# A change to a kernel

A Trainium2 kernel in Tile. Each change is traced through the code before it is run; then its result is given, and at the end why.

## The inputs

From the reference program:

~~~python
D_MODEL = 1024
BATCH = 1
SEQ = 512
DEPTH = 2
GRID_W = 64
CTX_LEN = 256
HEAD_DIM = 64
GROUP_WIDTH = D_MODEL // 4
MIX_WIDTH = 4 * GROUP_WIDTH
S5_WIDTH = GROUP_WIDTH
S5_CH = 16
S5_GROUPS = S5_WIDTH // S5_CH
S5_STATE = 64
NA_HEADS = GROUP_WIDTH // HEAD_DIM
NA_KR = 8
NA_KC = 16
GQA_Q_HEADS = GROUP_WIDTH // HEAD_DIM
GQA_KV_HEADS = max(GQA_Q_HEADS // 2, 1)
GQA_GROUP = GQA_Q_HEADS // GQA_KV_HEADS
GQA_BLOCK = 128
LRU_WIDTH = GROUP_WIDTH
LRU_BLOCKS = GROUP_WIDTH // HEAD_DIM
LRU_BLOCK_DIM = LRU_WIDTH // LRU_BLOCKS
LRU_CONV = 4
LRU_C = 8.0
D_FF = ((8 * D_MODEL // 3 + 127) // 128) * 128
FFN_RES = 0.5
ROPE_BASE = 10000.0
EPS = 1e-6
N_MOD = 9
IN_SPLITS = (S5_WIDTH,
             NA_HEADS * HEAD_DIM, NA_HEADS * HEAD_DIM, NA_HEADS * HEAD_DIM,
             GQA_Q_HEADS * HEAD_DIM, GQA_KV_HEADS * HEAD_DIM, GQA_KV_HEADS * HEAD_DIM,
             LRU_WIDTH, LRU_WIDTH)
IN_COLS = sum(IN_SPLITS)
~~~

The reference program's inputs, by name, type and shape:

~~~text
x: float32 [1, 512, 1024]
c: float32 [1, 1024]
ctx: float32 [1, 256, 1024]
c_ctx: float32 [1024]
w_ada: float32 [2, 1024, 9216]
b_ada: float32 [2, 9216]
g_ffn1: float32 [2, 1024]
w_ffn1_in: float32 [2, 1024, 5632]
w_ffn1_out: float32 [2, 2816, 1024]
g_mix: float32 [2, 1024]
w_in: float32 [2, 1024, 2048]
w_out: float32 [2, 1024, 1024]
s5_lambda_re: float32 [2, 2, 16, 64]
s5_lambda_im: float32 [2, 2, 16, 64]
s5_log_step: float32 [2, 2, 16]
s5_b_re: float32 [2, 2, 16, 64, 16]
s5_b_im: float32 [2, 2, 16, 64, 16]
s5_c_re: float32 [2, 2, 16, 16, 64]
s5_c_im: float32 [2, 2, 16, 16, 64]
s5_d: float32 [2, 256]
s5_w_glu: float32 [2, 256, 256]
na_rpb: float32 [2, 4, 15, 31]
gqa_q_norm: float32 [2, 64]
gqa_k_norm: float32 [2, 64]
lru_conv_w: float32 [2, 4, 256]
lru_conv_b: float32 [2, 256]
lru_w_a: float32 [2, 2, 4, 64, 64]
lru_b_a: float32 [2, 2, 256]
lru_w_x: float32 [2, 2, 4, 64, 64]
lru_b_x: float32 [2, 2, 256]
lru_lambda: float32 [2, 2, 256]
g_ffn2: float32 [2, 1024]
w_ffn2_in: float32 [2, 1024, 5632]
w_ffn2_out: float32 [2, 2816, 1024]
g_final: float32 [1024]
~~~

## The kernel

This version passes the check below. Parts that the changes do not touch are left out, as marked.

~~~python
import math
from contextlib import ExitStack, contextmanager
import numpy as np
import concourse.bass as bass
import concourse.tile as tile
from concourse import mybir
from concourse._compat import with_exitstack
F32 = mybir.dt.float32
F32R = mybir.dt.float32r
AF = mybir.ActivationFunctionType
ALU = mybir.AluOpType
P = 128
D = 1024
NT = D // P
TL = 512
TC = 256
TT = TL + TC
DFF = 2816
NFF = DFF // P
EPS = 1e-6
SLOTS = {"e": 8, "l": 12, "z": 5, "g": 16}
LOG2E = 1.0 / math.log(2.0)
LN2_1 = 0.693359375
LN2_2 = math.log(2.0) - LN2_1
ROUND = 12582912.0
# ... lines 26 to 31 stand in the diff
        self.ctx = ctx
        ent = ctx.enter_context
        self.const = ent(tc.tile_pool(name="const", bufs=1))
        self.small = ent(tc.tile_pool(name="small", bufs=4))
        self.wraw = ent(tc.tile_pool(name="wraw", bufs=3))
        self.wb = ent(tc.tile_pool(name="wb", bufs=2))
        self.psb = ent(tc.tile_pool(name="psb", bufs=2, space=bass.MemoryType.PSUM))
        self.psm = ent(tc.tile_pool(name="psm", bufs=2, space=bass.MemoryType.PSUM))
        self.pool = ent(tc.tile_pool(name="p", bufs=1))
        self.dram = ent(tc.tile_pool(name="dram", bufs=1, space=bass.MemoryType.DRAM))
        self.uid = 0
        self.pin = tc.keep_in_program_order
    def t(self, tag, dt=F32):
        return self.pool.tile([P, TT + 2], dt, name=self.nm(tag), tag=tag, bufs=SLOTS[tag])
    def bank(self, name, tag="psm"):
        return self.psm.tile([P, 512], F32, name=self.nm(name), tag=tag)
    def nm(self, s):
        self.uid += 1
        return f"{s}_{self.uid}"
    def setup(self):
        nc, c = self.nc, self.const
        self.ident = c.tile([P, P], F32, name="ident")
# ... lines 54 to 58 left out
        self.R = c.tile([P, TT], F32, name="R")
# ... lines 60 to 74 left out
        scale = [self.ada_first(1024 + 256 * c) for c in range(4)]
        raws = []
        for c in range(4):
            scale[c][0]()
            raws.append(self.load_rows(c))
# ... lines 80 to 89 stand in the diff
            for i in range(2):
                self.transpose_rows(raws[c], i)
        quarter(0)
        w = [self.wsplit(raw, NT, 0) for raw in self.first]
        self.first = [(self.psb.tile([P, 1024], F32, name=self.nm("pi"), tag="psb"), x) for x in w]
        for c in range(4):
            for j in (2 * c, 2 * c + 1):
                self.hg_tile(j, 0, None, gs, TT)
            if c < 3:
                quarter(c + 1)
# ... lines 100 to 118 stand in the diff
        for part in (self.FIRST, self.REST):
            self.load_vectors(1, part)
        for t, s in ((self.cos, "k_cos"), (self.sin, "k_sin"), (self.perm, "k_perm"), (self.bones, "k_bones")):
            nc.sync.dma_start(t, self.A[s])
    def load_rpb(self):
# ... lines 124 to 128 left out
        nc.sync.dma_start(self.rpb[0:64].unsqueeze(0), z)
        nc.sync.dma_start(self.rpb[64 + m:128 + m].unsqueeze(0), z)
        nc.sync.dma_start(self.rpb[64:64 + m].unsqueeze(0), self.A["na_rpb"].rearrange("l h a b -> (l h a b)").unsqueeze(0))
# ... lines 132 to 134 left out
    def load_vectors(self, l, names=None):
        nc, A = self.nc, self.A
        pk = self.small.tile([P, TT], F32, name=self.nm("pack"), tag="sq", bufs=2)[:, :P]
# ... lines 138 to 156 left out
        ps = self.bank("pv", "pst")
        nc.tensor.transpose(ps[:, :n - r0], pk[:n - r0, :], self.ident[:n - r0, :n - r0])
        nc.vector.tensor_copy(self.cols[l][:, r0:n], ps[:, :n - r0])
        if l == 2:
# ... lines 161 to 165 left out
            self.sel = self.const.tile([P, 2], F32, name="sel")
# ... lines 167 to 173 left out
    def load_rows(self, c):
        cols = slice(256 * c, 256 * c + 256)
        x, ctx = self.A["x"][0][:, cols], self.A["ctx"][0][:, cols]
        raw = [self.t("g")[:, :TT].rearrange("p (t c) -> p t c", t=3) for _ in range(2)]
        for dst, src in ((raw[0], x[0:384]), (raw[1][:, 0:1], x[384:512]), (raw[1][:, 1:3], ctx)):
            self.nc.sync.dma_start(dst, src.rearrange("(t p) c -> p t c", p=P))
        return raw
    def transpose_rows(self, raw, i):
        nc = self.nc
        h = self.t("e")
        for k, (a, b, tag) in enumerate(((0, 4, "psm"), (4, 6, "pst"))):
            ps = self.bank("px", tag)[:, :(b - a) * P]
            for t in range(a, b):
                self.pin(nc.tensor.transpose(ps[:, (t - a) * P:(t - a + 1) * P], raw[t // 3][:, t % 3, i * P:(i + 1) * P], self.ident))
            self.pin((nc.vector.tensor_copy if k else nc.scalar.copy)(h[:, a * P:b * P], ps))
        self.h.append(h)
    def park(self):
        self.hd = self.dram.tile([NT, P, TT], F32, name=self.nm("hd"))
        for j in range(NT):
            self.nc.sync.dma_start(self.hd[j], self.h[j][:, :TT])
# ... lines 194 to 200 stand in the diff
            src = self.A["w_ada"][0, :, c0:c0 + 256].rearrange("(k p) c -> p k c", p=P)
            for a, b in ((0, 3), (3, 6), (6, 8)):
# ... lines 203 to 219 stand in the diff
        bias = self.col(l, "b_ada", c, n).rearrange("p (q b) -> p q b", b=parts[0].shape[2]).unsqueeze(3).to_broadcast(list(out.shape))
        for i, x in enumerate(parts):
            then(self.nc.vector.tensor_tensor(out, x, out if i else bias, ALU.add))
    def ada_steps(self, l, q, ring=None):
        nc = self.nc
        acc = []
        def rows(k0):
            raw = (ring() if ring else self.wraw).tile([P, 4, 512], F32, name=self.nm("wa"), tag="wraw")
            nc.sync.dma_start(raw, self.A["w_ada"][l, k0 * P:(k0 + 4) * P, q * 512:(q + 1) * 512].rearrange("(k p) c -> p k c", p=P))
            for k in range(4):
                for r in range(2):
                    s = self.s2[:, k0 + k, r:r + 1]
                    if k0 + k == 0:
                        acc.append(self.small.tile([P, TT], F32, name=self.nm("acc"), tag="sq", bufs=2)[:, :512])
                        nc.vector.tensor_scalar_mul(acc[r], raw[:, k], s)
                    else:
                        nc.vector.scalar_tensor_tensor(acc[r], raw[:, k], s, acc[r], ALU.mult, ALU.add)
            if k0:
                done()
        def done():
            ps, arow = self.bank("pa")[:, :256], self.t("z")[:, :256]
            for i in range(4):
                nc.tensor.matmul(ps[32 * i:32 * i + 32], lhsT=self.ones.to_broadcast([P, 32]), rhs=acc[i // 2][:, i % 2 * 256:i % 2 * 256 + 256],
                                 start=True, stop=True)
            nc.scalar.copy(arow, ps)
            pt = self.bank("pt", "pst")[:, :256]
            for b in range(2):
                nc.tensor.transpose(pt[:, b * P:(b + 1) * P], arow[:, b * P:(b + 1) * P], self.ident)
            self.ada_add(l, 4 * q, [pt.rearrange("p (b r h x) -> p h b r x", b=2, r=2, h=2)[:, :, :, :, 0]])
        return [lambda k=k: rows(k) for k in (0, 4)]
    def gain_scale(self, l, gname, mi):
        gs = self.small.tile([P, NT, 2], F32, name=self.nm("gs"), tag="gs", bufs=2)
        g = self.col(l, gname, 0, 8).unsqueeze(2).to_broadcast([P, NT, 2])
        self.nc.vector.scalar_tensor_tensor(gs, self.mods[l][:, 8 * mi:8 * mi + 8, :], 1.0, g, ALU.add, ALU.mult)
        return gs
    def gate(self, l, mi, f):
        gt = self.small.tile([P, NT, 2], F32, name=self.nm("gt"), tag="gt", bufs=2)
        self.nc.vector.tensor_scalar_mul(gt, self.mods[l][:, 8 * mi:8 * mi + 8, :], f)
# ... lines 258 to 268 stand in the diff
            self.hg = []
        h, lo = self.t("g", F32R), self.t("g", F32R)
        self.hg.append((h, lo))
        if mi is not None:
            self.hg_shift(j, l, mi)
        for a, b, i in self.segs(nt):
            then = self.pin if mi is None else lambda i: i
            then(nc.scalar.activation(h[:, 2 + a:2 + b], self.h[j][:, a:b], AF.Copy, scale=gs[:, j, i:i + 1]))
            then(nc.vector.scalar_tensor_tensor(lo[:, 2 + a:2 + b], self.h[j][:, a:b], gs[:, j, i:i + 1],
                                                h[:, 2 + a:2 + b].bitcast(F32), ALU.mult, ALU.subtract))
        if mi is not None:
            self.sq_tile(j, nt)
    def sq_tile(self, j, nt, eng=None):
# ... lines 282 to 284 left out
        else:
            sq = self.small.tile([P, TT], F32, name=self.nm("sq"), tag="sq", bufs=2)
            nc.scalar.square(sq[:, :nt], self.h[j][:, :nt])
            (eng or nc.gpsimd).tensor_add(self.ssq[:, :nt], self.ssq[:, :nt], sq[:, :nt])
    def exp_small(self, pool, out, x, then=lambda i: i):
        V, sh = self.nc.vector, list(out.shape)
        k, r, p = (pool.tile(sh, F32, name=self.nm(t), tag=t + str(sh[1]), bufs=1) for t in ("ex_k", "ex_r", "ex_p"))
        i = pool.tile(sh, mybir.dt.int32, name=self.nm("ex_i"), tag="ex_i" + str(sh[1]), bufs=1)
        then(V.tensor_scalar(r, x, -104.0, 89.0, ALU.max, ALU.min))
        V.tensor_scalar(k, r, LOG2E, ROUND, ALU.mult, ALU.add)
        V.tensor_scalar_add(k, k, -ROUND)
        V.tensor_scalar_max(k, k, -127.0)
        for c in (LN2_1, LN2_2):
            V.scalar_tensor_tensor(r, k, -c, r, ALU.mult, ALU.add)
        V.tensor_scalar(p, r, 1.0 / 5040, 1.0 / 720, ALU.mult, ALU.add)
        for c in (1.0 / 120, 1.0 / 24, 1.0 / 6, 0.5, 1.0, 1.0):
            V.tensor_mul(p, p, r)
            V.tensor_scalar_add(p, p, c)
        V.tensor_scalar(i, k, 127.0, 8388608.0, ALU.add, ALU.mult)
# ... lines 304 to 311 stand in the diff
        V.tensor_scalar(t.bitcast(I32), v.bitcast(I32), 1, None, ALU.logical_shift_right)
        V.tensor_scalar(r.bitcast(I32), t.bitcast(I32), -1.0, 1597463007.0, ALU.mult, ALU.add)
        for _ in range(3):
            V.scalar_tensor_tensor(t, r, -0.5, r, ALU.mult, ALU.mult)
            V.tensor_mul(t, t, v)
            V.scalar_tensor_tensor(r, t, 1.5, r, ALU.add, ALU.mult)
    def rms_factor(self, nt):
        nc = self.nc
        n = nt // P
        ps = self.bank("pr", "pst")
        for i in range(n):
            nc.tensor.matmul(ps[:, i:i + 1], lhsT=self.ssq[:, i * P:(i + 1) * P], rhs=self.ones, start=True, stop=True)
        r = self.small.tile([P, 8], F32, name=self.nm("r6"), tag="r6")
        self.rsqrt(r[:, :n], ps[:, :n], 1.0 / D)
        for b in range(0, n, 4):
            m = min(4, n - b)
            pb = self.bank("pb", "pst")
            for i in range(m):
                nc.tensor.matmul(pb[:, i * P:(i + 1) * P], lhsT=r[:, b + i:b + i + 1].to_broadcast([P, P]), rhs=self.ident,
                                 start=True, stop=True)
            nc.scalar.copy(self.R[:, b * P:(b + m) * P], pb[:, :m * P])
    def wload(self, src, k0, kn, c0, cn=256, pool=None):
        raw = (pool or self.wraw).tile([P, kn, cn], F32, name=self.nm("wr"), tag="wraw")
        self.nc.sync.dma_start(raw, src[k0 * P:(k0 + kn) * P, c0:c0 + cn].rearrange("(k p) c -> p k c", p=P))
        return raw
    def wsplit(self, raw, kn, o):
        nc = self.nc
        hi = self.wb.tile([P, 8, P], F32R, name=self.nm("wh"), tag="wh")
        lo = self.wb.tile([P, 8, P], F32R, name=self.nm("wl"), tag="wl")
# ... lines 341 to 343 left out
    def mm(self, chunks, w, xs, kn, k0=0, k1=None, then=lambda i: i):
        nc = self.nc
        hi, lo = w
        for k in range(k0, k1 or kn):
            xh, xl = xs(k)
            for i, (wt, xt) in enumerate(((hi, xl), (lo, xh), (hi, xh))):
                for dst, (a, b) in chunks:
                    then(nc.tensor.matmul(dst, lhsT=wt[:, k, :], rhs=xt[:, a:b], start=(k == 0 and i == 0),
                                          stop=(k == kn - 1 and i == 2)))
    def hgx(self, k):
        return self.hg[k]
    def in_tile(self, w, nt):
        ps = self.psb.tile([P, 1024], F32, name=self.nm("pi"), tag="psb")
        self.mm(self.in_chunks(ps, nt), w, self.hgx, NT)
        return ps
    def in_chunks(self, ps, nt):
        return (ps[:, 254:512], (0, 258)), (ps[:, 512:256 + nt], (258, nt + 2))
    def ffn(self, l, w_in, w_out, gate, nt, finish, hooks=(), late=None, ring=None):
        nc, tc = self.nc, self.tc
        hooks = list(hooks)
        raws = {}
        def pair(f):
            if f >= NFF:
                return
# ... lines 368 to 386 stand in the diff
                    parts = ((0, 256, pb[:, 256:512]), (256, nt, pc[:, :nt - 256]))
# ... lines 388 to 404 stand in the diff
            nc.gpsimd.tensor_sub(ul[:, :nt], tb[:, :nt], uh[:, :nt].bitcast(F32))
            return uh, ul
        u = {0: ff_in(0)}
        f0 = 0
        for gi, fn in enumerate(FF):
            for f in range(f0, f0 + fn):
                if f + 1 < NFF:
                    u[f + 1] = ff_in(f + 1)
                if f == f0 + fn - 1:
                    raw = self.wload(w_out, f0, fn, 0, pool=ring)
# ... lines 415 to 419 left out
            if last and not finish:
                self.last_group(w_out, f0, fn, raw, ring, u, gate)
                continue
            for j in range(NT):
                if j and j % 2 == 0:
                    raw = self.wload(w_out, f0, fn, j * P, pool=ring)
# ... lines 426 to 440 left out
    def last_group(self, w_out, f0, fn, raw, ring, u, gate):
# ... lines 442 to 444 left out
        for j in range(NT):
            if j and j % 2 == 0:
                raw = self.wload(w_out, f0, fn, j * P, pool=ring)
# ... lines 448 to 461 left out
    def split_kept(self, raw, kn, j):
        nc = self.nc
        o = j % 2 * P
        if j < 2 or j > 5:
# ... lines 466 to 468 left out
            hi, lo = (w[:, :, o:o + P] for w in self.pair)
        else:
            hi, lo = (self.t("g", F32R)[:, :kn * P].rearrange("p (k c) -> p k c", k=kn) for _ in range(2))
        src = raw[:, :, o:o + P]
# ... lines 473 to 477 left out
        sq = self.ssq[:, c]
        if j:
            sq = self.small.tile([P, TT], F32, name=self.nm("sq"), tag="sq", bufs=2)[:, c]
# ... lines 481 to 483 left out
        self.sq = sq
# ... lines 485 to 492 left out
        ps = self.bank("pf", "pst")
# ... lines 494 to 498 left out
    def sums(self, hf, c):
        nc = self.nc
        ps = self.bank("pr", "psm")
        for i in range(2):
            for k, t in enumerate((self.ssq[:, c], self.sq)[:hf + 1]):
                nc.tensor.matmul(ps[:, i:i + 1], lhsT=t[:, i * P:(i + 1) * P], rhs=self.ones, start=(k == 0), stop=(k == hf))
        self.r = self.small.tile([P, 8], F32, name=self.nm("r6"), tag="r6")
        self.rsqrt(self.r[:, :2], ps[:, :2], 1.0 / D)
    def final(self, hf):
        nc = self.nc
        for i in range(2):
            for b in range(2):
                t, o = self.tok[2 * hf + i][b], (2 * hf + i) * P
                if (i + b) % 2:
                    nc.scalar.activation(t, t, AF.Copy, scale=self.r[:, i:i + 1])
# ... lines 514 to 516 left out
LOG2PI = 1.0 / (2.0 * math.pi)
PI_1 = 6.28125
PI_2 = 0.0019340515136718750
PI_3 = 2.0 * math.pi - PI_1 - PI_2
NC5 = 95
AHEAD = 2000
GLU_AT = 8
UNITS = (3, 1)
SPLIT_AT = 3
# ... lines 526 to 535 stand in the diff
        self.parts = {}
    def t(self, tag, dt=F32, w=TT):
        return self.n.t(tag, dt)[:, :w]
    def psb(self, name):
        return self.n.psb.tile([P, 1024], F32, name=self.n.nm(name), tag="psb")
    def small_t(self, w, tag, bufs=6):
        return self.n.small.tile([P, w], F32, name=self.n.nm(tag), tag=tag, bufs=bufs)
    def unit_t(self, tag, bufs=3):
        return self.X.tile([P, TT], F32, name=self.n.nm(tag), tag=tag, bufs=bufs)
    def run(self, w_in, w_out, gate, finish):
        n, nt = self.n, self.ntq
        self.w_in = w_in
        n.park()
        side = self.beside()
        for i, (jt, m, tag, way) in enumerate(self.TILES):
            if i % 2 == 0:
                with self.tc.high_priority(offset=AHEAD):
                    raw = n.wload(self.w_in, 0, NT, (jt - jt % 2) * P)
            with self.tc.high_priority(offset=AHEAD):
                w = n.wsplit(raw, NT, (i % 2) * P)
# ... lines 556 to 558 left out
        for _ in self.units:
# ... lines 560 to 562 left out
    def scratch(self, name):
        if hasattr(self, "X"):
            self.held.__exit__(None, None, None)
        if name:
            self.held = self.tc.tile_pool(name=self.n.nm(name), bufs=1, reuse_waits="tile")
# ... lines 568 to 574 left out
        self.units = self.attention()
# ... lines 576 to 583 left out
    def evac(self, ps, nt, tag, way):
        n, nc = self.n, self.nc
        with self.tc.high_priority(offset=AHEAD):
            bc = n.small.tile([P, 2], F32, name=n.nm("bc"), tag="bc")
# ... lines 588 to 599 left out
    def split(self, src, nt, tag="l", slow=False):
        nc = self.nc
        hi, lo = self.t("l", F32R), self.t(tag, F32R)
# ... lines 603 to 608 left out
    def lru(self):
# ... lines 610 to 627 left out
        for ct in range(2):
# ... lines 629 to 636 left out
            st = []
# ... lines 638 to 670 left out
    def lru_gate(self):
        nc, nt = self.nc, self.ntq
        for ct in range(2):
# ... lines 674 to 676 left out
            self.Y[6 + ct] = y
    def softplus_neg(self, o, lam):
        nc, n = self.nc, self.n
        ab, y, z, z2, s = (self.small_t(4, x, 1) for x in ("sp_ab", "sp_y", "sp_z", "sp_z2", "sp_s"))
        nc.vector.tensor_scalar(ab, lam, -1.0, None, ALU.mult)
        nc.vector.tensor_max(ab, ab, lam)
        nc.vector.tensor_scalar_mul(ab, ab, -1.0)
        n.exp_small(n.small, y, ab)
# ... lines 685 to 690 left out
            nc.vector.tensor_mul(s, s, z2)
            nc.vector.tensor_scalar_add(s, s, 1.0 / k)
        nc.vector.tensor_mul(s, s, z)
        nc.vector.tensor_scalar_mul(s, s, 16.0)
        nc.vector.tensor_scalar(o, lam, -1.0, 0.0, ALU.mult, ALU.max)
# ... lines 696 to 703 stand in the diff
        if bias is None:
# ... lines 705 to 715 stand in the diff
        todo, at = [], {}
        for prep, units in [self.gqa(0), self.gqa(1), self.na(0), self.na(1)]:
            for i, f in enumerate(prep):
                at.setdefault(max(len(todo) - len(prep) + i, 0), []).append(f)
            todo += units
# ... lines 721 to 736 stand in the diff
        out = []
        m = len(units)
        for u, (score, blocks, vs) in enumerate(units):
            def first(u=u, score=score):
                if u == 0:
                    st["sm"] = self.small_t(8, "sm", 3)
                st[u] = score(st["sm"][:, u:u + 1])
            def second(u=u, blocks=blocks):
                p = st[u]
# ... lines 746 to 752 stand in the diff
                    st["o"] = self.n.bank("po")
# ... lines 754 to 761 stand in the diff
        return out
    def part_of(self, o, u):
        a, c = u % 2 * 64, u // 2 * P
        return o[a:a + 64, c:c + P]
    def factors(self, sm, m):
# ... lines 767 to 769 left out
        ps = n.bank("py", "pst")
        for u in range(m):
            nc.tensor.matmul(self.part_of(ps, u), lhsT=rs[:, u:u + 1].to_broadcast([P, 64]), rhs=n.ident, start=True, stop=True)
        f = self.t("e", w=512)[:, :64 * m]
        nc.scalar.copy(f, ps[:, :64 * m])
        return f
    def ctx_units(self, qs, ks, vs, y, r=lambda qi, hh: -1.0):
        nc = self.nc
        units = []
        for u in range(4):
            qi, hh = u // 2, u % 2
            def score(acc, qi=qi, hh=hh):
                ps = self.psb("pc")
                self.scores(ps[:, :TC], qs(hh)[:, TL + qi * P:TL + (qi + 1) * P], ks(hh), TL, TT)
                p = self.unit_t("P")
                self.softmax(p[:, :TC], ps[:, :TC], acc, r=r(qi, hh))
                return p
            units.append((score, 2, lambda i, hh=hh: vs(i, hh)))
        return self.group(units, lambda o, r: nc.vector.tensor_mul(y()[:, TL:TT], o[:, :TC], r[:, :TC]))
    def gqa_norm(self):
        n, nc = self.n, self.nc
        self.gts = [self.out[k] for k in (8, 9, 10)]
        self.nts = (self.ntq, self.ntq, TT)
# ... lines 793 to 818 stand in the diff
        for a, b, _ in n.segs(TT):
            pb = n.bank("pb", "pst")
            for o in range(a, b, P):
                nc.tensor.matmul(pb[:, o - a:o - a + P], lhsT=self.rx[:, o:o + P], rhs=n.ident, start=True, stop=True)
            nc.vector.scalar_tensor_tensor(src[:, a:b], src[:, a:b], n.col(self.l, "qk", 1), pb[:, :b - a], ALU.mult, ALU.mult)
    def gqa_turn(self):
        n, nc = self.n, self.nc
        for src in self.gts:
            pr = n.bank("pr", "pst")
# ... lines 828 to 832 left out
    def stack_q(self, src, nt, scale=1.0, tag="g"):
        nc, out = self.nc, []
        for hh in range(2):
            a, b = 64 * hh, 64 - 64 * hh
            q = self.n.t(tag, F32R)
            nc.scalar.activation(q[a:a + 64, :nt], src[a:a + 64, :nt], AF.Copy, scale=scale)
# ... lines 839 to 842 left out
    def stack_k(self, src, hh, tag="g"):
        nc = self.nc
        a, b = 64 * hh, 64 - 64 * hh
        kh, kl = self.n.t(tag, F32R), self.n.t(tag, F32R)
# ... lines 847 to 851 left out
    def stack_ks(self, src):
        nc = self.nc
        kh, kl, kh2, kl2 = (self.n.t("g", F32R) for _ in range(4))
# ... lines 855 to 860 left out
        return (kh, kl), (kh2, kl2)
    def gqa(self, kv):
        n, nc, nt = self.n, self.nc, self.ntq
        keep = {}
        tag = "g" if kv else "e"
        def keys():
            keep["k"] = self.stack_k(self.gts[2], kv, tag)
            self.Y[4 + kv] = self.t("l")
        def queries():
            keep["q"] = self.stack_q(self.gts[kv], nt, tag=tag)
        def v(kt, hh=0):
            return self.gv[:, kt * P + kv * 64:kt * P + kv * 64 + 64]
        units = []
        for u in range(8):
            qi, hh = u // 2, u % 2
            def score(acc, qi=qi, hh=hh):
                ps = self.psb("ps")
# ... lines 878 to 890 stand in the diff
    def na_gather(self, head):
        nc, d = self.nc, self.n.rpb
        g = self.t("e")
        rows = g[:, :384].rearrange("(c r) x -> r c x", r=8)
        for rq in range(8):
            src = bass.AP(d.tensor, d.offset + 64 + ((self.l * 4 + head) * 15 + 7 - rq) * 31 - 16, [[1, 16], [31, 8], [1, 48]])
            nc.sync.dma_start(rows[rq].rearrange("c (k m) -> c k m", k=8), src)
        return g[:, :384].rearrange("p (k m) -> p k m", k=8)
    def na_bias(self, gs, v):
        G = self.nc.gpsimd
        bt = [self.t("e", w=512) for _ in range(2)]
        m0 = (16, 8, 0)[v]
        for hh in range(2):
            G.memset(bt[hh][:, 256:512], 0.0)
            G.tensor_add(bt[hh][:, :256].rearrange("p (m k) -> p m k", k=8), gs[hh][:, :, m0:m0 + 32].rearrange("p k m -> p m k"),
                         self.mask[:, v * 256:v * 256 + 256].rearrange("p (m k) -> p m k", k=8))
        return bt
    def na(self, ht):
        n, nc, nt = self.n, self.nc, self.ntq
# ... lines 910 to 927 left out
        units = []
        for u in range(8):
            qi, hh = u // 2, u % 2
# ... lines 931 to 934 left out
                ps = self.psb("ps")[:, :512]
# ... lines 936 to 948 left out
        todo = self.group(units, done)
        if self.need_ctx:
            todo = mixed(todo, self.ctx_units(lambda hh: keep["q"][hh], lambda hh: keep["k"][hh], lambda i, hh: v_at(7 + i, hh), y))
# ... lines 952 to 963 left out
    def s5(self):
# ... lines 965 to 970 left out
        def first(pr):
            g0 = 2 * pr
            U, T = x([P, 2, P], "U", 2), x([P, 2, P], "T", 2)
            for g in range(2):
                nc.sync.dma_start(U[:, g, :], self.ud[g0 + g].rearrange("h s c -> s h c"))
            nc.sync.dma_start(T, co.td[:, g0:g0 + 2])
            Gs, Ws = [], []
            for d in range(2):
                W, tab = x([P, 2, 2, P], "W", 4), x([P, 2, 2 * NC5], "tab", 4)
                nc.sync.dma_start(W, co.wd[:, 8 * d + pr])
                nc.sync.dma_start(tab, co.tab[:, 8 * d + pr])
                C, S = tab[:, 0], tab[:, 1]
                px = n.bank("px")
                for g in range(2):
                    nc.tensor.matmul(px[:, g * NC5:(g + 1) * NC5], lhsT=W[:, 0, g], rhs=U[:, g, 33 * d:33 * d + NC5],
                                     start=True, stop=True)
                pv = px[:, :2 * NC5]
                tz = self.t("z")
                t1, t2, z = (tz[:, i * 2 * NC5:(i + 1) * 2 * NC5] for i in range(3))
                V.tensor_mul(t1, pv, C)
                V.tensor_mul(t2[0:64], pv[64:128], S[64:128])
                V.tensor_mul(t2[64:128], pv[0:64], S[0:64])
                V.tensor_add(t1, t1, t2)
                w = (lambda y: y) if d == 0 else rev
                for g in range(2):
                    c = slice(g * NC5, (g + 1) * NC5)
                    rho = co.rho[:, 16 * d + g0 + g:16 * d + g0 + g + 1].to_broadcast([P, NC5])
                    V.tensor_tensor_scan(w(z[:, c]), rho, w(t1[:, c]), 0.0, ALU.mult, ALU.add)
                V.tensor_mul(t2[0:64], z[64:128], S[64:128])
                V.tensor_mul(t2[64:128], z[0:64], S[0:64])
                G.tensor_mul(z, z, C)
                G.tensor_sub(z, z, t2)
                Gs.append(z)
                Ws.append(W)
            return g0, U, T, Gs, Ws
        def second(g0, U, T, Gs, Ws):
# ... lines 1007 to 1016 left out
            Y = x([P, 2, 96], "Y", 2)
# ... lines 1018 to 1032 left out
    def s5_glu(self):
        n, nc, l, nt = self.n, self.nc, self.l, self.ntq
        nch = nt // 8
        ys, parts = [], []
# ... lines 1037 to 1044 left out
        raw = n.wload(self.A["s5_w_glu"][l], 0, 2, 0)
# ... lines 1046 to 1055 left out
        self.parts[k] = self.split(self.Y[k], self.ntq, "l" if k in (4, 5, 2) else "z", k in self.ORDER[:4])
    def out_proj(self, w_out, gate, finish):
        n, nt = self.n, self.ntq
        for k in self.ORDER[4:]:
            self.part(k)
        for j in range(NT):
            if j % 2 == 0:
                raw = n.wload(w_out, 0, NT, j * P)
            hi, lo = n.wsplit(raw, NT, (j % 2) * P)
# ... lines 1065 to 1075 left out
def mixed(units, more):
    for i in range(0, len(more), 2):
        at = MIX_AT + 2 * i
# ... lines 1079 to 1081 left out
    (p, (st, cnt)) = [list(x) for x in ap.ap]
    return bass.AP(ap.tensor, ap.offset + (cnt - 1) * st, [p, [-st, cnt]])
def by_columns(ap, way):
    st = [list(x) for x in ap.ap]
# ... lines 1086 to 1104 left out
    for v, (c0, w0) in enumerate(((0, 0), (16, 8), (48, 32))):
# ... lines 1106 to 1121 left out
class S5Coef:
    def __init__(self, net, l):
        self.n, self.l = net, l
        self.nc, self.tc, self.A = net.nc, net.tc, net.A
        d = net.dram
        self.wd = d.tile([P, 16, 2, 2, P], F32, name=f"s5w{l}")
        self.tab = d.tile([P, 16, 2, 2 * NC5], F32, name=f"s5tab{l}")
        self.kk = d.tile([16, 16, 240], F32, name=f"s5k{l}")
        self.td = d.tile([P, 16, P], F32, name=f"s5td{l}")
    def steps(self):
        pool = lambda x: self.tc.tile_pool(name=self.n.nm(x), bufs=1, reuse_waits="tile")
        def first():
            self.pa, self.pw = pool("s5a"), pool("s5b")
            self.Z, self.W = self.pa.__enter__(), self.pw.__enter__()
            self.base()
        def second():
# ... lines 1138 to 1145 left out
        st = [first, second, lambda: self.load(0)]
        for d in range(2):
            st.append(lambda d=d: self.bc(d))
            w = [lambda g=g: self.weights(g) for g in range(16 * d, 16 * d + 16, 2)]
            st += w[:5] + ([lambda: self.load(1)] if d == 0 else []) + w[5:]
        return st + [last]
    def s(self, tag, w=32):
        return self.W.tile([P, w], F32, name=self.n.nm(tag), tag=tag)
    def base(self):
        n, nc, A, l = self.n, self.nc, self.A, self.l
        V = nc.vector
        if not hasattr(n, "sgn"):
# ... lines 1158 to 1160 left out
            V.memset(n.halfpi, math.pi / 2)
        sgn = n.sgn
        lrow = self.s("lrow", 256)
        for i, src in enumerate((A["s5_lambda_re"], A["s5_lambda_im"])):
            for k in range(2):
                nc.scalar.dma_start(lrow[:32, i * P + 64 * k:i * P + 64 * k + 64], src[l].rearrange("d g p -> (d g) p"))
        dt = self.s("dt")
        nc.scalar.dma_start(dt, A["s5_log_step"][l].rearrange("d g -> (d g)").unsqueeze(0).to_broadcast([P, 32]))
        ps = n.bank("pl")
        for i in range(2):
            n.pin(nc.tensor.transpose(ps[:, 32 * i:32 * i + 32], lrow[:32, i * P:(i + 1) * P], n.ident[:32, :32]))
        n.exp_small(self.W, dt, dt, n.pin)
        lr, li = self.s("lr"), self.s("li")
        n.pin(V.tensor_copy(lr, ps[:, 0:32]))
        n.pin(V.tensor_copy(li, ps[:, 32:64]))
        x, k, mag = self.s("x"), self.s("k"), self.s("mag")
        V.tensor_mul(mag, lr, dt)
        n.exp_small(self.W, mag, mag)
        V.tensor_mul(x, li, dt)
        V.tensor_scalar(k, x, LOG2PI, ROUND, ALU.mult, ALU.add)
        V.tensor_scalar_add(k, k, -ROUND)
        for c in (PI_1, PI_2, PI_3):
            V.scalar_tensor_tensor(x, k, -c, x, ALU.mult, ALU.add)
# ... lines 1184 to 1186 left out
        V.tensor_scalar(ab, x, -1.0, None, ALU.mult)
        V.tensor_max(ab, ab, x)
        nc.scalar.activation(self.us, x, AF.Sin)
        nc.scalar.activation(self.uc, ab, AF.Sin, bias=n.halfpi, scale=-1.0)
# ... lines 1191 to 1218 left out
        for m in (1, 2, 4):
            t3 = tp[:, :32 * m].rearrange("p (a b) -> p a b", b=32)
            br, bi = (z[:, m].unsqueeze(1).to_broadcast([P, m, 32]) for z in (AR, AI))
            lo, up = slice(1, m + 1), slice(m + 1, 2 * m + 1)
# ... lines 1223 to 1232 left out
    def load(self, d):
        n, nc, A, l = self.n, self.nc, self.A, self.l
        self.B = [self.s("B0", 256), self.s("B1", 256)]
        for i, src in enumerate((A["s5_b_re"], A["s5_b_im"])):
# ... lines 1237 to 1250 left out
    def bc(self, d):
        n, nc = self.n, self.nc
        V = nc.vector
        def t(tag):
            return self.W.tile([P, 16, 16], F32, name=n.nm(tag), tag=tag)
# ... lines 1256 to 1270 left out
    def tables(self):
# ... lines 1272 to 1291 left out
        for g in range(0, 16, 4):
            tb = [self.W.tile([P, 4, NC5], F32, name=n.nm(x), tag=x) for x in ("tbc", "tbs", "tbt")]
            C, S, T = tb
# ... lines 1295 to 1312 left out
            for d in range(2):
                k = 8 * d + g // 2
                for ri in range(2):
                    dst = self.tab[64 * ri:64 * ri + 64, k:k + 2]
# ... lines 1317 to 1319 left out
    def weights(self, g0):
# ... lines 1321 to 1324 left out
        sh = [P, 2, 8, 16]
        w4 = lambda z: z.rearrange("p g (s h) -> p g s h", s=8)
        def t(tag):
            return self.W.tile([P, 2, P], F32, name=n.nm(tag), tag=tag)
        T = t("wt")
# ... lines 1330 to 1337 left out
        W = t("ww0")
        combine(W, self.BB, 0, 1)
        ps = n.bank("pw")
# ... lines 1341 to 1377 left out
def spread(hooks, steps, first=0):
    ends = [sum(FF[:i + 1]) - 1 for i in range(len(FF))]
    free = [f for f in range(first, NFF) if f not in ends]
    for i, s in enumerate(steps):
        hooks[free[i * len(free) // len(steps)]].append(s)
@with_exitstack
def body(ctx: ExitStack, tc: tile.TileContext, A, out):
# ... lines 1385 to 1387 left out
    for l in range(2):
        last = l == 1
        hooks = [[] for _ in range(NFF)]
        if l == 0:
            for i, f in enumerate([s for q in (4, 5) for s in n.ada_steps(0, q)]):
                hooks[1 + i].append(f)
            spread(hooks, [s for q in range(6, 18) for s in n.ada_steps(0, q)], 5)
# ... lines 1395 to 1400 stand in the diff
            if j == 0:
                st[key] = n.gain_scale(l, gname, m + 1)
            n.hg_tile(j, l, m, st[key], nt)
        n.ffn(l, A["w_ffn1_in"][l], A["w_ffn1_out"][l], lambda: n.gate(l, 2, 0.5), TT, fin, hooks,
              None if l else n.setup_rest)
        n.rms_factor(TT)
        nt = TL if last else TT
        mx = Mixer(n, l, not last)
        mx.run(A["w_in"][l], A["w_out"][l], n.gate(l, 5, 1.0), lambda j: fin(j, l, "ffn2", "g_ffn2", 6, nt))
        n.rms_factor(nt)
        hooks = [[] for _ in range(NFF)]
# ... lines 1412 to 1415 left out
        with tc.tile_pool(name=n.nm("ring"), bufs=3 if last else 2, reuse_waits="tile") as more:
            ring.append(more)
# ... lines 1418 to 1424 left out
def kernel(**inputs):
# ... lines 1426 to 1431 left out
    for name, a in given.items():
        arrays[f"in_{name}_dram"] = a
        A[name] = nc.dram_tensor(f"in_{name}_dram", a.shape, mybir.dt.from_np(a.dtype), kind="ExternalInput").ap()
# ... lines 1435 to 1439 left out
~~~

## The check

Each version is built for the chip and then run in the instruction-level simulator with its race detector on. The run must end, and the outputs must be finite and agree with the reference within bounds. A version can fail by a data race, a semaphore race, a deadlock, NaN or inf, wrong values, a read of memory that it has not written, or a refusal by the build. The simulator fills memory that was never written with NaN and refuses most reads of bytes that still belong to an earlier tile. Tile gives a tile its slot at its first write; tiles of one tag take their slots in the order in which the code first writes them, while other ready work may be reordered; a deadlock over slots is found when the kernel is built.

## Change 1, to the kernel above

~~~diff
--- before.py
+++ after.py
@@ -26,6 +26,12 @@
 FF = (5, 5, 4, 4, 4)
 FINAL_AT = 2
 SUMS_AT = 1
+class Halves:
+    def __init__(self, tiles):
+        self.tiles = [t[:, :512].rearrange("p (k c) -> p k c", k=4) for t in tiles]
+    def __getitem__(self, at):
+        p, k, c = at
+        return self.tiles[k // 4][p, k % 4, c]
 class Net:
     def __init__(self, ctx, tc, A, out):
         self.tc, self.nc, self.A, self.out = tc, tc.nc, A, out
@@ -80,10 +86,12 @@
             if c == 0:
                 w_in = self.A["w_ffn1_in"][0]
                 self.first = [self.wload(w_in, 0, NT, o, P) for o in (0, DFF)]
+        raw1 = [self.wload(w_in, 0, NT, o + P, P) for o in (0, DFF)]
         self.h = []
         gs = self.small.tile([P, NT, 2], F32, name="gs0", tag="gs", bufs=2)
         def quarter(c):
             scale[c][1]()
+            scale[c][2]()
             j = slice(2 * c, 2 * c + 2)
             g = self.col(0, "g_ffn1", 0, 8)[:, j].unsqueeze(2).to_broadcast([P, 2, 2])
             self.pin(nc.vector.scalar_tensor_tensor(gs[:, j], self.mods[0][:, 8 + 2 * c:10 + 2 * c, :], 1.0, g, ALU.add, ALU.mult))
@@ -100,19 +108,38 @@
             for k in (2 * c, 2 * c + 1):
                 for ps, x in self.first:
                     self.mm(self.in_chunks(ps, TT)[1:], x, self.hgx, NT, k, k + 1, self.pin)
+        self.second = []
+        for raw, tag in zip(raw1, "lz"):
+            hi, lo = (Halves([self.t(tag, F32R) for _ in range(2)]) for _ in range(2))
+            for b in range(2):
+                src = raw[:, 4 * b:4 * b + 4, :]
+                self.pin(nc.scalar.copy(hi.tiles[b], src))
+                self.pin(nc.vector.tensor_sub(lo.tiles[b], src, hi.tiles[b].bitcast(F32)))
+            self.second.append((self.bank("pi"), (hi, lo)))
         for j in range(NT):
             self.sq_tile(j, TT, nc.vector)
     def setup_rest(self):
         nc = self.nc
-        shift = [self.ada_first(256 * c) for c in range(4)]
-        for load, _ in shift:
+        shift = [self.ada_first(256 * c, "pst") for c in range(4)]
+        for load, _, _ in shift:
             load()
-        for c, (_, work) in enumerate(shift):
-            work()
+        def first(c):
             for j in (2 * c, 2 * c + 1):
-                self.hg_shift(j, 0, 0)
                 for ps, x in self.first:
-                    self.mm(self.in_chunks(ps, TT)[:1], x, self.hgx, NT, j, j + 1)
+                    self.mm(self.in_chunks(ps, TT)[:1], x, self.hgx, NT, j, j + 1, self.pin)
+        for c, (_, sums, close) in enumerate(shift):
+            sums()
+            for k in (2 * c, 2 * c + 1):
+                for ps, x in self.second:
+                    self.mm(((ps, (258, TT + 2)),), x, self.hgx, NT, k, k + 1, self.pin)
+            if c:
+                first(c - 1)
+            close()
+            for j in (2 * c, 2 * c + 1):
+                self.hg_shift(j, 0, 0, self.pin)
+            if c == 2:
+                self.early()
+        first(3)
         self.rms_factor(TT)
         self.load_rpb()
         self.load_vectors(0, self.REST)
@@ -194,7 +221,7 @@
     def unpark(self, j, nt):
         self.h[j] = self.t("e")
         self.nc.sync.dma_start(self.h[j][:, :nt], self.hd[j, :, :nt])
-    def ada_first(self, c0):
+    def ada_first(self, c0, tag="psm"):
         nc = self.nc
         w = []
         def load():
@@ -203,17 +230,20 @@
                 t = self.t("l")[:, :(b - a) * 256].rearrange("p (k c) -> p k c", c=256)
                 nc.sync.dma_start(t, src[:, a:b])
                 w.extend(t[:, i] for i in range(b - a))
-        def work():
-            ps, arow = self.bank("pa")[:, :256], self.t("z")[:, :256]
+        arow = []
+        def sums():
+            ps = self.bank("pa", tag)[:, :256]
+            arow.append(self.t("z")[:, :256])
             for k in range(NT):
                 o = 32 * (k % 4)
                 self.pin(nc.tensor.matmul(ps[o:o + 32], lhsT=self.s2w[:, 2 * k:2 * k + 32], rhs=w[k], start=(k < 4), stop=(k >= 4)))
-            self.pin(nc.scalar.copy(arow, ps))
+            self.pin(nc.scalar.copy(arow[0], ps))
+        def close():
             pt = self.bank("pt", "pst")[:, :4]
             for b in range(2):
-                self.pin(nc.tensor.matmul(pt[:, 2 * b:2 * b + 2], lhsT=arow[:, b * P:(b + 1) * P], rhs=self.sel, start=True, stop=True))
+                self.pin(nc.tensor.matmul(pt[:, 2 * b:2 * b + 2], lhsT=arow[0][:, b * P:(b + 1) * P], rhs=self.sel, start=True, stop=True))
             self.ada_add(0, c0 // P, [pt.rearrange("p (q b r) -> p q b r", q=1, r=2)], self.pin)
-        return load, work
+        return load, sums, close
     def ada_add(self, l, c, parts, then=lambda i: i):
         n = parts[0].shape[1] * parts[0].shape[2]
         out = self.mods[l][:, c:c + n, :].rearrange("p (q b) r -> p q b r", b=parts[0].shape[2])
@@ -258,11 +288,11 @@
         return gt
     def segs(self, nt):
         return ((0, TL, 0),) if nt == TL else ((0, TL, 0), (TL, TT, 1))
-    def hg_shift(self, j, l, mi):
+    def hg_shift(self, j, l, mi, then=lambda i: i):
         h, lo = self.hg[j]
         sh = self.mods[l][:, 8 * mi + j, :]
-        self.nc.scalar.copy(h[:, 0:2], sh)
-        self.nc.vector.tensor_sub(lo[:, 0:2], sh, h[:, 0:2].bitcast(F32))
+        then(self.nc.scalar.copy(h[:, 0:2], sh))
+        then(self.nc.vector.tensor_sub(lo[:, 0:2], sh, h[:, 0:2].bitcast(F32)))
     def hg_tile(self, j, l, mi, gs, nt):
         nc = self.nc
         if j == 0:
@@ -304,8 +334,9 @@
         V.tensor_mul(out, p, i.bitcast(F32))
     def rsqrt(self, r, src, scale):
         V, sh = self.nc.vector, list(r.shape)
-        v, t = (self.small.tile([P, int(np.prod(sh[1:]))], F32, name=self.nm(x), tag=x + str(len(sh)), bufs=2) for x in ("rs_v", "rs_t"))
-        if len(sh) == 3:
+        w, k = int(np.prod(sh[1:])), len(sh)
+        v, t = (self.small.tile([P, 36 if k == 3 else 8], F32, name=self.nm(x), tag=x + str(k), bufs=1 if k == 3 else 2)[:, :w] for x in ("rs_v", "rs_t"))
+        if k == 3:
             v, t = (z.rearrange("p (a b) -> p a b", b=sh[2]) for z in (v, t))
         I32 = mybir.dt.int32
         V.tensor_scalar(v, src, scale, EPS, ALU.mult, ALU.add)
@@ -368,19 +399,25 @@
             raws[f] = (self.wload(w_in, 0, NT, f * P), self.wload(w_in, 0, NT, DFF + f * P))
         def ff_in(f):
             if late and f < 2:
-                ra, rb = [self.wload(w_in, 0, NT, o + P, P) for o in (0, DFF)] if f else (None, None)
-                o = 0
+                if f == 0:
+                    late()
+                    pa, pb = (ps for ps, _ in self.first)
+                    aparts, parts = (((0, nt, x[:, 256:256 + nt]),) for x in (pa, pb))
+                    sa, sb = (x[:, 254:256] for x in (pa, pb))
+                else:
+                    ps = [self.bank("pi", "pst")[:, :258] for _ in range(2)]
+                    for x, (_, w) in zip(ps, self.second):
+                        self.mm(((x, (0, 258)),), w, self.hgx, NT)
+                    aparts, parts = (((0, 256, x[:, 2:258]), (256, nt, y)) for x, (y, _) in zip(ps, self.second))
+                    sa, sb = (x[:, 0:2] for x in ps)
             else:
                 if f % 2 == 0:
                     pair(f)
                 ra, rb = raws[f - f % 2]
                 o = (f % 2) * P
-            if late and f == 0:
-                late()
-                pa, pb = (ps for ps, _ in self.first)
-                parts = ((0, nt, pb[:, 256:256 + nt]),)
-            else:
                 pa = self.in_tile(self.wsplit(ra, NT, o), nt)
+                aparts = ((0, nt, pa[:, 256:256 + nt]),)
+                sa = pa[:, 254:256]
                 if f == 0:
                     pb, pc = self.bank("pi"), self.bank("pi")
                     self.mm(((pb[:, 254:512], (0, 258)), (pc[:, :nt - 256], (258, nt + 2))), self.wsplit(rb, NT, o), self.hgx, NT)
@@ -388,17 +425,19 @@
                 else:
                     pb = self.in_tile(self.wsplit(rb, NT, o), nt)
                     parts = ((0, nt, pb[:, 256:256 + nt]),)
+                sb = pb[:, 254:256]
             bc = self.small.tile([P, 2], F32, name=self.nm("bc"), tag="bc")
             ta = self.t("z")
             tb = self.t("z")
-            nc.vector.tensor_copy(bc, pa[:, 254:256])
-            nc.vector.tensor_mul(ta[:, :nt], pa[:, 256:256 + nt], self.R[:, :nt])
+            nc.vector.tensor_copy(bc, sa)
+            for a, b, p in aparts:
+                nc.vector.tensor_mul(ta[:, a:b], p, self.R[:, a:b])
             for a, b, i in self.segs(nt):
                 nc.scalar.activation(ta[:, a:b], ta[:, a:b], AF.Silu, bias=bc[:, i:i + 1])
             for a, b, p in parts:
                 nc.vector.tensor_mul(tb[:, a:b], p, self.R[:, a:b])
             for a, b, i in self.segs(nt):
-                nc.vector.scalar_tensor_tensor(tb[:, a:b], tb[:, a:b], pb[:, 254 + i:255 + i], ta[:, a:b], ALU.add, ALU.mult)
+                nc.vector.scalar_tensor_tensor(tb[:, a:b], tb[:, a:b], sb[:, i:i + 1], ta[:, a:b], ALU.add, ALU.mult)
             uh = self.t("l", F32R)
             ul = self.t("l", F32R)
             nc.scalar.copy(uh[:, :nt], tb[:, :nt])
@@ -526,10 +565,12 @@
 MIX_AT = 2
 FIRST_UNITS = 1
 LAG = 0
+LAGS = (0, 2, 3)
 class Mixer:
     def __init__(self, net, l, need_ctx):
         self.n, self.l, self.need_ctx = net, l, need_ctx
         self.nc, self.tc, self.A = net.nc, net.tc, net.A
+        self.pin = net.tc.keep_in_program_order
         self.ntq = TT if need_ctx else TL
         self.Y = [None] * NT
         self.out = {}
@@ -696,8 +737,8 @@
         nc.vector.scalar_tensor_tensor(o, o, 8.0, s, ALU.mult, ALU.add)
     def scores(self, dst, q, k, a, b):
         kh, kl = k
-        self.nc.tensor.matmul(dst, lhsT=q, rhs=kl[:, a:b], start=True, stop=False)
-        self.nc.tensor.matmul(dst, lhsT=q, rhs=kh[:, a:b], start=False, stop=True)
+        self.pin(self.nc.tensor.matmul(dst, lhsT=q, rhs=kl[:, a:b], start=True, stop=False))
+        self.pin(self.nc.tensor.matmul(dst, lhsT=q, rhs=kh[:, a:b], start=False, stop=True))
     def softmax(self, p, s, acc, bias=None, r=-1.0):
         nc = self.nc
         mx = self.small_t(1, "mx")
@@ -705,11 +746,11 @@
             bias = self.n.zero.to_broadcast(list(s.shape))
         nc.vector.tensor_tensor_reduce(p, s, bias, r, 3.0e38, ALU.add, ALU.min, accum_out=mx)
         nc.scalar.activation(p, p, AF.Exp, bias=mx, scale=-1.0, accum_out=acc)
-    def transposed(self, dst, blocks, scalar):
+    def transposed(self, dst, blocks, scalar, then=lambda i: i, tag="pst"):
         n, nc = self.n, self.nc
-        ps = n.bank("pt", "pst")
+        ps = n.bank("pt", tag)
         for i, blk in enumerate(blocks):
-            nc.tensor.transpose(ps[:, i * P:(i + 1) * P], blk, n.ident)
+            then(nc.tensor.transpose(ps[:, i * P:(i + 1) * P], blk, n.ident))
         w = len(blocks) * P
         (nc.scalar.copy if scalar else nc.vector.tensor_copy)(dst, ps[:, :w])
     def attention(self):
@@ -721,16 +762,16 @@
         m = len(todo)
         for i, k in enumerate(self.ORDER[:4]):
             at.setdefault(m - SPLIT_AT + i, []).append(lambda k=k: self.part(k))
-        for i in range(m + 2):
+        for i in range(m + LAGS[2]):
             for f in at.get(i, ()):
                 f()
             if i == 0:
                 yield
             if i == GLU_AT:
                 self.s5_glu()
-            for lag in range(3):
+            for stage, lag in enumerate(LAGS):
                 if 0 <= i - lag < m:
-                    todo[i - lag][lag]()
+                    todo[i - lag][stage]()
             yield
     def group(self, units, done):
         st = {}
@@ -746,7 +787,7 @@
                 pt = self.unit_t("PT", 4)
                 h = (blocks + 1) // 2 if blocks > 4 else blocks
                 for c, b in enumerate(range(0, blocks, h)):
-                    self.transposed(pt[:, b * P:(b + h) * P], [p[:, i * P:(i + 1) * P] for i in range(b, b + h)], (c + u) % 2)
+                    self.transposed(pt[:, b * P:(b + h) * P], [p[:, i * P:(i + 1) * P] for i in range(b, b + h)], (c + u) % 2, self.pin)
                 st[u] = pt
             def third(u=u, blocks=blocks):
                 if u == 0:
@@ -754,8 +795,8 @@
                 if u % 2:
                     for i in range(blocks):
                         for hh in range(2):
-                            self.nc.tensor.matmul(self.part_of(st["o"], u - 1 + hh), lhsT=units[u - 1 + hh][2](i),
-                                                  rhs=st[u - 1 + hh][:, i * P:(i + 1) * P], start=(i == 0), stop=(i == blocks - 1))
+                            self.pin(self.nc.tensor.matmul(self.part_of(st["o"], u - 1 + hh), lhsT=units[u - 1 + hh][2](i),
+                                                           rhs=st[u - 1 + hh][:, i * P:(i + 1) * P], start=(i == 0), stop=(i == blocks - 1)))
                 if u == m - 1:
                     done(st["o"], self.factors(st["sm"], m))
             out.append((first, second, third))
@@ -793,26 +834,26 @@
         self.gq = self.small_t(1, "gq", 1)
         nc.vector.tensor_scalar_mul(self.gq, n.col(self.l, "qk", 0), -0.125)
         pn = n.bank("pn", "pst")
-        r = n.small.tile([P, 3, 6, 2], F32, name=n.nm("rq"), tag="rq", bufs=1)
+        at = [sum(m // P for m in self.nts[:i]) for i in range(4)]
         for i, (src, m) in enumerate(zip(self.gts, self.nts)):
             sq = self.t("l")
             nc.scalar.square(sq[:, :m], src[:, :m])
             for b in range(m // P):
-                o = i * 12 + b * 2
+                o = 2 * (at[i] + b)
                 nc.tensor.matmul(pn[:, o:o + 2], lhsT=sq[:, b * P:(b + 1) * P], rhs=n.bones, start=True, stop=True)
-        for i, m in enumerate(self.nts):
-            nb = m // P
-            n.rsqrt(r[:, i, :nb], pn[:, i * 12:i * 12 + 2 * nb].rearrange("p (b h) -> p b h", h=2), 1.0 / 64)
-        self.rq = r
+        nb = at[3]
+        r = n.small.tile([P, 18, 2], F32, name=n.nm("rq"), tag="rq", bufs=1)
+        n.rsqrt(r[:, :nb], pn[:, :2 * nb].rearrange("p (b h) -> p b h", h=2), 1.0 / 64)
+        self.rq = [r[:, at[i]:at[i + 1]] for i in range(3)]
         for src, m in zip(self.gts[:2], self.nts):
             nc.scalar.activation(src[:, :m], src[:, :m], AF.Copy, scale=self.gq)
         self.rx = self.t("l")
         nc.scalar.copy(self.rx[:, :TT].rearrange("p (b h c) -> p b h c", h=2, c=64),
-                       r[:, 2].unsqueeze(3).to_broadcast([P, 6, 2, 64]))
+                       self.rq[2].unsqueeze(3).to_broadcast([P, 6, 2, 64]))
         v = self.out[11]
         self.gv = self.t("l")
         for b in range(0, 6, 3):
-            self.transposed(self.gv[:, b * P:(b + 3) * P], [v[:, i * P:(i + 1) * P] for i in range(b, b + 3)], 1)
+            self.transposed(self.gv[:, b * P:(b + 3) * P], [v[:, i * P:(i + 1) * P] for i in range(b, b + 3)], 1, tag="psm")
     def gqa_scale(self):
         n, nc = self.n, self.nc
         src = self.gts[2]
@@ -878,13 +919,13 @@
                 for a, b, _ in n.segs(TT):
                     self.scores(ps[:, a:b], keep["q"][hh][:, qi * P:(qi + 1) * P], keep["k"], a, b)
                 p = self.unit_t("P")
-                self.softmax(p, ps[:, :TT], acc, r=self.rq[:, kv, qi, hh:hh + 1])
+                self.softmax(p, ps[:, :TT], acc, r=self.rq[kv][:, qi, hh:hh + 1])
                 return p
             units.append((score, 6, v))
         todo = self.group(units, lambda o, r: nc.vector.tensor_mul(self.Y[4 + kv][:, :TL], o, r))
         if self.need_ctx:
             todo = mixed(todo, self.ctx_units(lambda hh: keep["q"][hh], lambda hh: keep["k"], lambda i, hh: v(4 + i),
-                                              lambda: self.Y[4 + kv], lambda qi, hh: self.rq[:, kv, 4 + qi, hh:hh + 1]))
+                                              lambda: self.Y[4 + kv], lambda qi, hh: self.rq[kv][:, 4 + qi, hh:hh + 1]))
         return [keys, queries], todo
     W0 = (32, 24, 8, 0)
     MV = (2, 1, 1, 0)
@@ -1395,6 +1436,9 @@
         else:
             spread(hooks, [s for q in range(ADA_2, 18) for s in n.ada_steps(1, q)])
         for i, st in enumerate(n.s5c[l].steps()):
+            if l == i == 0:
+                n.early = st
+                continue
             hooks[S5_FIRST[i] if i < 3 else S5_AT + (i - 3) * S5_BY // 20].append(st)
         st = {}
         def fin(j, l=l, key="mix", gname="g_mix", m=3, nt=TT):
~~~

### Trace

1. Hunks in order.
- `Halves`: wraps two [128,512] views of pool tiles, indexed by k.
- `setup`: `raw1` adds two `wraw` loads; `quarter` calls `scale[c][2]()`; `self.second` takes 4 "l" tiles, 4 "z" tiles and two `self.bank("pi")` banks.
- `setup_rest`: shift sums use tag "pst"; pinned `second` and `first` matmuls; `self.early()` runs at c == 2.
- `ada_first`: `work` is split into `sums` and `close`.
- `hg_shift`: takes `then`.
- `rsqrt`: fixed widths, one buffer for the 3-D case.
- `ff_in`: f = 0 and f = 1 read `first` and `second`; f = 1 takes two "pst" banks.
- Mixer: `LAGS`, pinned `scores`, `transposed` and value matmuls, "psm" for `gv`, packed `rq`.
- `body`: for layer 0, S5 step 0 becomes `n.early` and leaves the hooks.

2. `raw1` in `wraw`, 3 buffers. `self.first` loads two, so `raw1[0]` takes the third slot and `raw1[1]` waits for one of the first pair. That pair is read by `wsplit` after `quarter(0)`. Could the sync queue, stalled there, withhold something `wsplit` needs? The scale loads and all `load_rows` calls precede it in the code. `w_in` is bound at c == 0. The wait is satisfied.

3. "z", 5 slots. Scale `arow` tiles rotate through and are free after each `close`. `second` then holds 4. In `setup_rest`, `arow` for c = 0 takes the fifth; c = 1 needs the slot back after `close()` of c = 0, which precedes `sums()` of c = 1. After c = 3 one is free. `ff_in(0)` wants `ta` and `tb`: `ta` takes it, `tb` waits for a "z" tile of `second`. Those are last read by PE in the f = 1 `self.mm`, which depends on neither `ta` nor `tb`; it needs two "pst" banks and `hg`. PE and VectorE have separate streams, so this alone does not form a cycle.

4. "l", 12 slots. `second` holds 4, leaving 8. The shift loads want 3 per c, 12 in all. Tiles 1 to 8 load; tile 9 (the third for c = 2) waits for `sums()` of c = 0, which reads tiles 1 to 3 only. Tile 12 waits for `sums()` of c = 1, which reads tiles 4 to 6. Each needed tile is already loaded, so the chain moves forward.

5. "psm", 2 slots. `def bank(self, name, tag="psm")`, and `self.psm` has `bufs=2`, so each of its tags has two banks; `psb` holds 2 × 2 banks, which with "psm" and "pst" makes 8. `self.second.append((self.bank("pi"), (hi, lo)))` runs twice with the default tag, so both "psm" slots belong to `second` from its first matmul.
- First write: `setup_rest`, c = 0, `self.mm(((ps, (258, TT + 2)),), x, self.hgx, NT, k, k + 1, self.pin)` for k = 0, 1, start on k = 0. Both banks gain slots here.
- c = 1 adds k = 2, 3; c = 2 adds k = 4, 5; c = 3 adds k = 6, 7, the stop.
- Last read: in `ff_in(1)`, `aparts, parts = (((0, 256, x[:, 2:258]), (256, nt, y)) ...`, with y the "psm" bank, multiplied by `self.R`.
The shift sums moved to "pst", which is consistent with both "psm" banks being occupied. The question is whether any other code between c = 0 and `ff_in(1)` asks for "psm".

6. `self.early()` is that candidate. In `body`, `if l == i == 0: n.early = st`, with `steps()` returning `[first, second, ...]`; `first` enters the two pools and calls `self.base()`. `base` holds `ps = n.bank("pl")`, with no tag, hence "psm". Then `n.pin(nc.tensor.transpose(ps[:, 32 * i:32 * i + 32], lrow[...], ...))` for i = 0, 1 is its first write. No diff hunk touches these lines.
At c == 2 both "psm" slots hold `second` banks, so "pl" needs one released.

7. Can the release come first? A release follows all accessors, which include:
- the c = 3 matmuls, pinned, on PE, later in code than the "pl" transposes, which are pinned on PE too;
- VectorE multiplies in `ff_in(1)`, later still.
If pinned instructions keep program order, the c = 3 `second` matmuls (k = 6, 7, with the stop) cannot issue before the "pl" transposes. The transposes cannot issue before a bank is released, and the bank is released only after those matmuls and their readers. That is a closed cycle: "pl" transpose → slot → `ff_in(1)` read → c = 3 matmul → "pl" transpose.
Would reordering rescue it? Only unpinned work may move, and both ends are pinned. VectorE closes it a second time: `n.pin(V.tensor_copy(lr, ps[:, 0:32]))` is pinned ahead of `hg_shift` for c = 3, whose tiles `first(3)` and the f = 1 matmuls over columns 0 to 258 need.
In the old code `first` ran from the ffn hooks at `S5_FIRST[0]` and nothing held "psm" for that long.

8. `ada_first` split: `arow` is filled by `sums` before `close` reads `arow[0]`; `scale` calls [0], [1], [2] in order. Sound.

9. `rsqrt`: with 8 columns, `rms_factor` asks n ≤ 6 and `sums` 2; for 3-D, at most 18 blocks × 2 = 36. In layer 1, 4 + 4 + 6 = 14 blocks make 28. The `pn` columns 2·(at[i]+b) stay below 36 of 512. The score reads index `rq[kv][:, qi]`, with 4 + qi ≤ 5 only when `need_ctx`. Sound.

10. `ff_in` columns: x[:, 0:2] holds the shift columns and x[:, 2:258] tokens 0 to 255, from chunk (0, 258); y of width 512 holds tokens 256 to 767, from chunk (258, 770). These match `segs` and R. `Halves` indexes k // 4 and k % 4 correctly. All operands are legal: the VectorE reads have one PSUM tensor each.

11. Mixer: `LAGS` (0, 2, 3) runs m + 3 trips, so the last `third` is at i = m + 2. `UNITS` and the left-out draining of `self.units` do not alter the earlier finding. "P" has 3 buffers and "PT" 4: scores for units i, i−1, i−2 are alive at once, which fits 3, and `second` frees the oldest.

12. Weighing: the waits in steps 2 to 4 resolve and the index changes hold. The "pl" bank is certain on every schedule: it is the third "psm" tile demanded while both slots are held by accumulations whose remaining pinned matmuls stand behind it. The forecast is a slot deadlock, found when the kernel is built.

Verdict before the run: it deadlocks (chance of passing: 5 in 100).

### Result

The version deadlocked.

~~~text
DeadlockException: Deadlock detected!
Tile sp_s_2741_19796 (needed by I-19829, InstMemset from kernel.py::730) is waiting for a slot of tag 'sp_s' of pool 'small' (bufs=1); all of that tag's slots are held by sp_s_863_6318.
Tile tbc_212_1216 (needed by I-1219, InstMemset from kernel.py::1336) is waiting for a slot of tag 'tbc' of pool 's5b_126' (bufs=1); all of that tag's slots are held by tbc_208_1159.
Tile tbs_213_1217 (needed by I-1220, InstMemset from kernel.py::1337) is waiting for a slot of tag 'tbs' of pool 's5b_126' (bufs=1); all of that tag's slots are held by tbs_209_1160.
Tile wh_187_980 (needed by I-982, InstTensorCopy from kernel.py::372) is waiting for a slot of tag 'wh' of pool 'wb' (bufs=2); all of that tag's slots are held by wh_38_207, wh_40_211.
Tile pack_171_877 (needed by I-878, InstDMACopy from kernel.py::172) is waiting for a slot of tag 'sq' of pool 'small' (bufs=2); all of that tag's slots are held by pack_167_856, pack_169_871.
Tile wa_236_1511 (needed by I-1512, InstDMACopy from kernel.py::258) is waiting for a slot of tag 'wraw' of pool 'wraw' (bufs=3); all of that tag's slots are held by wa_198_1100, wr_185_976, wr_186_978.
Tile pl_129_633 (needed by I-634, InstMatmult from kernel.py::1212) is waiting for a slot of tag 'psm' of pool 'psm' (bufs=2); all of that tag's slots are held by pi_91_435, pi_96_444.
If the tiles on a line above must be live at the same time, raise bufs= for their tag or give some of them another tag.
  line 1480, in kernel: with tile.TileContext(nc, schedule_with_timeline_sim=True) as tc:
~~~

## Trying a fix

Steps 5 to 7 already found it: `pl_129_633`, needed by I-634, waits for tag `psm` with bufs=2, and the holders `pi_91_435` and `pi_96_444` are the banks of `self.second`. The other lines follow from that stall; `pl` needs a bank from `pst`.

~~~diff
--- before.py
+++ after.py
@@ -1208,5 +1208,5 @@
         dt = self.s("dt")
         nc.scalar.dma_start(dt, A["s5_log_step"][l].rearrange("d g -> (d g)").unsqueeze(0).to_broadcast([P, 32]))
-        ps = n.bank("pl")
+        ps = n.bank("pl", "pst")
         for i in range(2):
             n.pin(nc.tensor.transpose(ps[:, 32 * i:32 * i + 32], lrow[:32, i * P:(i + 1) * P], n.ident[:32, :32]))
~~~

With `pst`, `pl` waits only for the shift sums of c = 2, which `arow` has already taken. The `pa` of c = 3 then follows `pt` of c = 2, and `pt` of c = 3 follows the pinned copies into `lr` and `li`; both releases come earlier in the code. The bank count stays at eight. The remaining risks are a left-out late reader of `ps`, another bank in the left-out lines, and pool space for the early S5 tiles. Chance of passing: 85 in 100.

The patched version passed the check.

The patched version passed; it was not run on a chip. The pass bears out that every listed wait came from this one stall. The patch cures the fault, and no part of the change is undone. `pl` now takes turns with `pa` and `pt` in "pst", so `pt` of c = 3 waits for the copies into `lr` and `li`.

## Why change 1 failed

A tile waits until a slot of its tag is released, and the release waits for every access of the tile that holds the slot. If every slot of the tag is held, and the first write of the waiting tile is pinned ahead of such an access of each holder on the same engine, neither can go first. The rule rests on the message and the pinned order in the code.

Before the change `base` ran from an ffn hook, and no "psm" bank was held open across `setup_rest`, so the default tag of `bank` did no harm.

On a chip. The build stops while the instructions are being ordered, so no program exists and nothing reaches a chip.

The trace in hindsight. The forecast was right, by the true cause. Steps 5 to 7 decided it, and they hold.

The finding of steps 3 and 4, that the "z" and "l" waits resolve, agrees with the message, which lists no "z" or "l" wait, and with the patched version, which passed with those lines unchanged. The first result could not settle steps 8 to 11, since the build stopped first. The pass of the patched version agrees with them, though it tests none of those hunks alone. In step 11 the draining of `self.units` rests on lines that are not printed.

To carry over. When a change keeps tiles of a tag open across a span of pinned work, or moves a call into such a span, list every tile of that tag that the span first writes, called code and default tags included, and count it against the slots that can be released before it.
